# Three-layer model forward pass with latent attention, pooling and gated linear attention

A Trainium2 kernel in raw Bass, and a series of changes to it. Each change is traced through the code, then its result is given.

SP streams the weights in units into two `raw` slots; the Scalar engine rounds each unit into `wh`, and Vector and Pool form the remainder in `wl`, so that PE multiplies with high and low parts through `three`. PE raises `products` once per finished block, and the engines that empty the banks raise `freed`. The weight parts and the DMA loads have semaphores of their own; most other hand-overs between the compute engines go through one step semaphore per engine: `step` counts and names an instruction, and `done` turns a name, with an iteration index inside a `Fori` loop, into a count to wait for. `program` is traced twice with the same `marks`, so that the second pass knows the counts and loop strides of steps that are traced later. The stages run in turn over shared buffers such as `h`, `m`, `uh`, `ul`, `cv` and the two halves of `sq`.

## The inputs

The reference program's inputs, by name, type and shape:

~~~text
x: float32 [1, 256, 1024]
meta_tokens: float32 [16, 1024]
norm_mix_pre: float32 [2, 1024]
norm_mix_post: float32 [2, 1024]
norm_ffn_pre: float32 [2, 1024]
norm_ffn_post: float32 [2, 1024]
mla_w_dqkv: float32 [1, 1024, 672]
mla_q_norm: float32 [1, 384]
mla_w_uq: float32 [1, 384, 1536]
mla_kv_norm: float32 [1, 256]
mla_w_ukv: float32 [1, 256, 2048]
mla_w_o: float32 [1, 1024, 1024]
pool_w_group: float32 [1, 4, 256, 256]
pool_scale: float32 [1, 1024]
ffn_w_up: float32 [2, 1024, 5632]
ffn_conv_w: float32 [2, 3, 5632]
ffn_conv_b: float32 [2, 5632]
ffn_w_down: float32 [2, 2816, 1024]
p_2: float32 [1, 1, 256, 256]
ln1_g_2: float32 [1, 1024]
w_in_2: float32 [1, 1024, 3088]
w_gate_up_2: float32 [1, 16, 256]
b_gate_2: float32 [1, 256]
conv_w_2: float32 [1, 3, 512]
gn_g_2: float32 [1, 128]
w_out_2: float32 [1, 1024, 1024]
ln2_g_2: float32 [1, 1024]
w_gate_upffn_2: float32 [1, 1024, 5632]
w_down_2: float32 [1, 2816, 1024]
ln3_g_2: float32 [1, 1024]
w_ple_gate_2: float32 [1, 1024, 1024]
w_ple_proj_2: float32 [1, 256, 1024]
lnf_g_2: float32 [1024]
~~~

## The kernel

This version passes the check below. Parts that the changes do not touch are left out, as marked.

~~~python
from contextlib import ExitStack
import numpy as np
import concourse.bass as bass
from concourse import mybir
F32 = mybir.dt.float32
F32R = mybir.dt.float32r
I32 = mybir.dt.int32
ALU = mybir.AluOpType
ACT = mybir.ActivationFunctionType
AX = mybir.AxisListType.X
LOOPED = ("e", "fpost0", "fpost1")
P = 128
D = 1024
DC = D // P
META, SEQ = 16, 256
T1 = META + SEQ
FF = 2816
FC = FF // P
NH, NOPE, ROPE, VD = 16, 64, 32, 64
QR, KVR = 384, 256
QC, KC = QR // P, KVR // P
TQ = 96
QT = [(0, 96), (96, 96), (192, 80)]
PTOFF = [0, T1, T1 + 176]
SCALE = float(NOPE + ROPE) ** -0.5
EPS = 1e-6
WINDOWS = (2, 4, 8, 16)
GH, GDK, GDV = 4, 64, 128
FAR, DIAGONAL = 7, 8
LEVEL_ORDER = [DIAGONAL] + list(range(8))
FIRST_LEVEL = LEVEL_ORDER[0]
LEVEL_BEFORE = {b: a for a, b in zip(LEVEL_ORDER, LEVEL_ORDER[1:])}
SLOT = 24 * P
NORM_BANK, R_BANK = 6, 7
PCOLS = {}
def _place(names):
    at = 0
    for name, n in names:
        PCOLS[name] = at
        at += n
    return at
NPAR = _place([("mix_pre0", 8), ("mix_pre1", 8), ("mix_post0", 8), ("mix_post1", 8),
# ... lines 43 to 47 left out
STREAM = [
# ... lines 49 to 61 left out
FIRST_UNIT, FIRST_BLOCK, UNITS, BLOCKS = {}, {}, [], []
# ... lines 63 to 70 left out
BY_NAME = {s[0]: s for s in STREAM}
for _i, _x in enumerate(BLOCKS):
    _x["before"] = next((j for j in range(_i - 1, -1, -1) if BLOCKS[j]["bank"] == _x["bank"]), None)
def vector_cols(n):
    return (3 * UNITS[n]["tiles"] // 4) * P
class Steps:
    def __init__(self, engine, sem, marks):
        self.engine, self.sem, self.marks = engine, sem, marks
        self.n, self.i = 0, None
    def enter(self, label, i):
        self.label, self.i, self.base = label, i, self.n
        self.stride = self.marks.get(("stride", self.engine, label), 1)
    def leave(self, iterations):
        stride = self.n - self.base
        self.marks[("stride", self.engine, self.label)] = stride
        self.n, self.i = self.base + stride * iterations, None
    def step(self, name=None):
        self.n += 1
        if name is not None:
            self.marks[name] = (self.engine, self.n, self.label if self.i is not None else None)
        return self.sem, 1
    def now(self):
        return self.sem, self.n if self.i is None else self.i * self.stride + self.n
def program(nc, dram, marks, final, stop=None):
    ctx = ExitStack()
    with ctx:
        def sb(name, shape, dt=F32, stack=None):
            return (stack or ctx).enter_context(nc.sbuf_tensor(name, shape, dt))
        def sem(name):
            return ctx.enter_context(nc.semaphore(name))
        step_sems = {e: sem(f"{e}_steps") for e in ("vector", "scalar", "pool", "tensor")}
        def done(name, i=None):
            engine, n, loop = marks.get(name, ("scalar", 1, None))
            stride = marks.get(("stride", engine, loop), 1)
            if final and name not in marks and not stop:
                raise KeyError(name)
            return step_sems[engine], n if i is None else i * stride + n
        products = sem("products")
        high_parts, low_parts_v, low_parts_g = sem("high_parts"), sem("low_parts_v"), sem("low_parts_g")
        freed = {"v": sem("freed_v"), "a": sem("freed_a")}
        loaded = [sem("weights_loaded_0"), sem("weights_loaded_1")]
        tables_in = sem("tables_in")
        h_in = [sem(f"h_in_{c}") for c in range(2)]
        p_in = sem("p_in")
        out_written = sem("out_written")
        raw = [sb(f"raw{s}", [P, SLOT]) for s in range(2)]
        wh = [sb(f"w_high{s}", [P, SLOT], F32R) for s in range(2)]
        wl = [sb(f"w_low{s}", [P, SLOT], F32R) for s in range(2)]
        par = sb("par", [P, NPAR])
        ident = sb("ident", [P, P])
        ones = sb("ones", [P, P])
        h = sb("h", [P, DC, T1])
        m = sb("m", [P, DC, T1])
        uh = sb("u_high", [P, DC, T1], F32R)
        ul = sb("u_low", [P, DC, T1], F32R)
        acc = sb("acc", [P, 2, 3 * P])
        sq = sb("sq", [P, 2, T1])
        rows = sb("r_rows", [P, T1])
# ... lines 129 to 131 left out
        ny = sb("norm_y", [P, 8])
        warm = sb("warm", [P, 1])
        psg = sb("pool_gains", [P, 8])
        diag = sb("norm_diag", [P, 8 * P])
# ... lines 136 to 139 left out
        Q = sb("q_heads", [96, NH, T1], stack=mla)
        K = sb("k_heads", [96, NH, T1], stack=mla)
        V = sb("v_tokens", [96, 3, D], stack=mla)
# ... lines 143 to 145 left out
        att = ExitStack()
        rope = sb("rope", [P, 2, T1], stack=att)
        ropeR = sb("rope_r", [P, 2, T1], stack=att)
        ra = sb("rope_a", [P, T1], stack=att)
        rb = sb("rope_b", [P, T1], stack=att)
        kr = sb("k_rope", [P, T1], stack=att)
        cmask = sb("causal", [96, 96], stack=att)
        mx = sb("row_max", [96, 2, 3], stack=att)
        nb = sb("neg_max", [96, 2, 3], stack=att)
        sm = sb("row_sum", [96, 2, 3], stack=att)
        rc = sb("row_inv", [96, 2, 3], stack=att)
        Pp = sb("probs", [96, 2, 560], stack=att)
        PT = sb("probs_t", [96, 2, 528], stack=att)
        att.close()
        pl = ExitStack()
        pa = sb("pool_in", [P, 4, 16 + T1], stack=pl)
        pb = sb("pool_sum", [P, 4, 16 + T1], stack=pl)
        icnt = sb("inv_count", [P, 4, T1], stack=pl)
        pl.close()
        gq = sb("gla_q", [P, 512])
        gk = sb("gla_k", [P, 512])
        pre = sb("gla_pre", [P, 512])
        suf = sb("gla_suf", [P, 512])
        eq = sb("gla_exp_pre", [P, 512])
        ek = sb("gla_exp_suf", [P, 512])
        ql = sb("gla_q_level", [P, 512])
        kl = sb("gla_k_level", [P, 512])
        gv = sb("gla_v", [P, 2, 512])
        Sd = sb("gla_s_diag", [P, 2, 4 * P])
        S01 = sb("gla_s_far", [P, 2, 2 * P])
        lmask = sb("level_masks", [P, 8, P], I32)
        wgu = sb("w_gate_up", [16, 256])
        glr = sb("gate_low_rank", [P, 256])
        bank = [ctx.enter_context(nc.psum_tensor(f"bank{b}", [P, 512], F32)) for b in range(8)]
        def pcol(name, j=0, n=1):
            return par[:, bass.ds(PCOLS[name] + j, n)]
        block = ctx.enter_context(nc.Block())
        @block.sync
        def _(sp):
            sp.dma_start(h[:, 0:4, :], dram["h0"][:, 0:4, :]).then_inc(h_in[0], 16)
            sp.dma_start(h[:, 4:8, :], dram["h0"][:, 4:8, :]).then_inc(h_in[1], 16)
            def slot_free(n):
                sp.wait_ge(high_parts, n - 1)
                sp.wait_ge(low_parts_v, n - 1)
                sp.wait_ge(low_parts_g, n - 1)
            for name, units, tiles, _, _ in STREAM:
                n0, cols, src = FIRST_UNIT[name], tiles * P, dram["w_" + name]
                if units < 8:
                    for u in range(units):
                        n = n0 + u
                        if n >= 2:
                            slot_free(n)
                        sp.dma_start(raw[n % 2][:, 0:cols], src[u, :, :]).then_inc(loaded[n % 2], 16)
                        if n == 0:
                            for dst, key in ((par[:, :], "par"), (ident[:, :], "ident"),
                                             (rope[:, :, :], "rope"), (cmask[:, :], "cmask")):
                                sp.dma_start(dst, dram[key]).then_inc(tables_in, 16)
                else:
                    with sp.Fori(0, units // 2) as i:
                        for k in range(2):
                            n = 2 * i + (n0 + k)
                            slot_free(n)
                            sp.dma_start(raw[(n0 + k) % 2][:, 0:cols], src[2 * i + k, :, :])\
                                .then_inc(loaded[(n0 + k) % 2], 16)
                if name == "down0":
                    sp.wait_ge(*done("att out 7 low"))
                    sp.dma_start(icnt[:, :, :], dram["icnt"]).then_inc(tables_in, 16)
                if name == "down1":
                    sp.wait_ge(*done("pool mixed low 3"))
                    sp.wait_ge(*done("pool mixed high 3"))
                    sp.dma_start(lmask[:, :, :], dram["lmask"]).then_inc(tables_in, 16)
                    sp.dma_start(wgu[:, :], dram["wgu"]).then_inc(tables_in, 16)
                if name == "wout":
                    sp.wait_ge(*done("conv y low 3"))
                    sp.dma_start(cv[:, :, 0:SEQ], dram["p_t"]).then_inc(p_in, 16)
            if stop:
                return
            for c in range(2):
                sp.wait_ge(*done(f"final {4 * c + 3}"))
                sp.dma_start(dram["out"][:, 4 * c:4 * c + 4, :], m[:, 4 * c:4 * c + 4, 0:SEQ])\
                    .then_inc(out_written, 16)
            sp.wait_ge(out_written, 32)
        def through(n):
            return UNITS[n]["first"] + UNITS[n]["blocks"]
        @block.tensor
        def _(pe):
            S = Steps("tensor", step_sems["tensor"], marks)
            def parts_ready(n, i=None):
                at = n + 1 if i is None else 2 * i + (n + 1)
                pe.wait_ge(high_parts, at)
                pe.wait_ge(low_parts_v, at)
                pe.wait_ge(low_parts_g, at)
            def bank_free(b, i=None, stride=0):
                before = BLOCKS[b]["before"]
                if before is not None:
                    x = BLOCKS[before]
                    pe.wait_ge(freed[x["eng"]], x["freed"] if i is None else i * stride + x["freed"])
            def three(out, hi, lo, rhi, rlo, start, stop):
                nc.tensor.matmul(out, hi, rhi, start=start, stop=False)
                nc.tensor.matmul(out, hi, rlo, start=False, stop=False)
                return nc.tensor.matmul(out, lo, rhi, start=False, stop=stop)
            def weights(n, j):
                return wh[n % 2][:, j * P:(j + 1) * P], wl[n % 2][:, j * P:(j + 1) * P]
            def unit(n, T, xs, chunk_ready=None, middle=None, i=None):
                U = UNITS[n]
# ... lines 251 to 265 left out
            def blocks_in_turn(n, T, operands, kc):
                U = UNITS[n]
                parts_ready(n)
                for b in range(U["blocks"]):
                    bank_free(U["first"] + b)
                    for k in range(kc):
                        hi, lo = weights(n, k * U["blocks"] + b)
                        rhi, rlo = operands(b, k)
                        last = three(bank[BLOCKS[U["first"] + b]["bank"]][:, 0:T], hi, lo, rhi, rlo,
                                     k == 0, k == kc - 1)
                    last.then_inc(products, 1)
            def norm_sums(name, after, squares):
                pe.wait_ge(*done(after))
                for c, x in enumerate(squares):
                    last = nc.tensor.matmul(bank[NORM_BANK][:, c:c + 1], x, ones[:, 0:1], start=True, stop=True)
                last.then_inc(*S.step(f"{name} sums"))
            def norm_rows(name, outs):
                pe.wait_ge(*done(f"{name} diagonal"))
                for c, out in enumerate(outs):
                    last = nc.tensor.matmul(out, ones[:, :], diag[:, c * P:c * P + out.shape[1]], start=True, stop=True)
                last.then_inc(*S.step(f"{name} rows"))
            def token_rows(b, n, at=0):
                return [bank[b][:, at + i * P:at + min((i + 1) * P, n)] for i in range(-(-n // P))]
            def u_ready(name):
                def wait(c):
                    i, k = (c // 2, c % 2) if name == "e" and c < DC - 2 else (None, c)
                    pe.wait_ge(*done(f"{name} u high {k}", i))
                    pe.wait_ge(*done(f"{name} u low {k}", i))
                return wait
            def squares(a, n):
                return [acc[:, a, i * P:(i + 1) * P] for i in range(-(-n // P))]
            def ffn_up(l, T, sums_name):
                n0 = FIRST_UNIT[f"up{l}"]
                us = (uh, ul)
                unit(n0, T, us, u_ready(sums_name))
                norm_sums(sums_name, f"{sums_name} squares", squares(0, T))
                unit(n0 + 1, T, us, None, lambda: norm_rows(sums_name, token_rows(R_BANK, T)))
                with pe.Fori(0, (FC - 2) // 2) as i:
                    for k in range(2):
                        unit(n0 + 2 + k, T, us, i=i)
            def ffn_down(l, T):
                n0 = FIRST_UNIT[f"down{l}"]
                def x_ready(j):
                    i, k = (j // 2, j % 2) if j < FC - 2 else (None, j)
                    pe.wait_ge(*done(f"x high {l} {k}", i))
                    pe.wait_ge(*done(f"x low {l} {k}", i))
                unit(n0, T, (xh, xl), x_ready)
                unit(n0 + 1, T, (xh, xl))
                with pe.Fori(0, (DC - 2) // 2) as i:
                    for k in range(2):
                        unit(n0 + 2 + k, T, (xh, xl), i=i)
            pe.wait_ge(*done("constants"))
            n = FIRST_UNIT["dq"]
            pe.wait_ge(tables_in, 64)
            unit(n, T1, (uh, ul), u_ready("a0"))
            norm_sums("a0", "a0 squares", squares(0, T1))
# ... lines 322 to 351 left out
            for s in range(NH + 2):
                if s < NH:
                    X, Y = bank[s % 2], bank[2 + s % 2]
# ... lines 355 to 389 left out
            def att_ready(k):
                pe.wait_ge(*done(f"att out {k} high"))
                pe.wait_ge(*done(f"att out {k} low"))
# ... lines 393 to 408 left out
            for g in range(4):
                pe.wait_ge(*done(f"pool mixed high {g}"))
                pe.wait_ge(*done(f"pool mixed low {g}"))
                for b in range(2 * g, 2 * g + 2):
                    B = UNITS[n]["first"] + b
# ... lines 414 to 429 left out
            def level(l):
                if l == DIAGONAL:
                    pe.wait_ge(freed["v"], BLOCKS[FIRST_BLOCK["gin_k"] + 1]["freed"])
                    pe.wait_ge(*done("gate inputs"))
                else:
                    pe.wait_ge(*done(f"level {l} q"))
# ... lines 436 to 452 left out
            T = SEQ
# ... lines 454 to 457 left out
            pe.wait_ge(freed["v"], BLOCKS[FIRST_BLOCK["gin_a"]]["freed"])
            pe.wait_ge(tables_in, 16 * 7)
            for pair in range(2):
                last = nc.tensor.matmul(bank[6][:, pair * SEQ:(pair + 1) * SEQ], wgu[:, pair * P:(pair + 1) * P],
# ... lines 462 to 484 left out
            level(LEVEL_ORDER[8])
            pe.wait_ge(*done(f"level {LEVEL_ORDER[8]} kept 1"))
            pe.wait_ge(freed["a"], BLOCKS[FIRST_BLOCK["gin_v"] + 3]["freed"])
            for head in range(GH):
                pair, half = head // 2, head % 2
                o = bank[6 + pair]
                at, ch = half * SEQ, slice(head * P, (head + 1) * P)
                nc.tensor.matmul(o[:, at:at + P], gv[:, 0, ch], Sd[:, half, pair * 2 * P:(pair * 2 + 1) * P],
                                 start=True, stop=True)
                nc.tensor.matmul(o[:, at + P:at + 2 * P], gv[:, 0, ch], S01[:, half, pair * P:(pair + 1) * P],
                                 start=True, stop=False)
                last = nc.tensor.matmul(o[:, at + P:at + 2 * P], gv[:, 1, ch],
                                        Sd[:, half, (pair * 2 + 1) * P:(pair * 2 + 2) * P], start=False, stop=True)
            last.then_inc(*S.step("gla out"))
            norm_sums("gn", "gla out squares",
                      [(eq, ek)[c // 4][:, (c % 4) * P:(c % 4 + 1) * P] for c in range(8)])
            norm_rows("gn", [bank[6 + c // 4][:, (c % 4) * P:(c % 4 + 1) * P] for c in range(8)])
            def mix_ready(k):
                kind = "gla mix" if k < 4 else "conv y"
                pe.wait_ge(*done(f"{kind} high {k % 4}"))
                pe.wait_ge(*done(f"{kind} low {k % 4}"))
            for u in range(4):
                unit(FIRST_UNIT["wout"] + u, T, (xh, xl), mix_ready if u == 0 else None)
            for k in range(2):
                pe.wait_ge(*done(f"p high {k}"))
                pe.wait_ge(*done(f"p low {k}"))
            blocks_in_turn(FIRST_UNIT["pproj"], T, lambda b, k: (xh[:, 8 + k, 0:T], xl[:, 8 + k, 0:T]), 2)
            if stop and stop[1] == "gla":
                return
            ffn_up(2, T, "f2")
            ffn_down(2, T)
            n = FIRST_UNIT["pgate"]
            unit(n, T, us, u_ready("e"))
            norm_sums("e", "e squares", squares(0, T))
            unit(n + 1, T, us, None, lambda: norm_rows("e", token_rows(R_BANK, T)))
            unit(n + 2, T, us)
            unit(n + 3, T, us)
            norm_sums("out", "out squares", squares(0, T))
            norm_rows("out", token_rows(R_BANK, T))
        @block.scalar
        def _(act):
            S = Steps("scalar", step_sems["scalar"], marks)
            def high(n, i=None):
                cols, U = UNITS[n]["tiles"] * P, UNITS[n]
                at = 16 * (n // 2 + 1)
                act.wait_ge(loaded[n % 2], at if i is None else 16 * i + at)
                if n >= 2:
                    at = through(n - 2)
                    act.wait_ge(products, at if i is None else i * 2 * UNITS[n - 2]["blocks"] + at)
                nc.scalar.activation(wh[n % 2][:, 0:cols], raw[n % 2][:, 0:cols], ACT.Copy).then_inc(high_parts, 1)
            def block_done(b, i=None, stride=0):
                act.wait_ge(products, b + 1 if i is None else i * stride + (b + 1))
            def square(name, c, src, T, sem_and_1, k=None, i=None):
                if i is not None and name != "e":
                    act.wait_ge(*done(f"{name} acc {k}", i - 1))
                elif i is not None:
                    pass
                elif c >= 2 and name in LOOPED:
                    act.wait_ge(*done(f"{name} acc {c % 2}", (DC - 4) // 2))
                elif c >= 2:
                    act.wait_ge(*done(f"{name} acc {c - 2}"))
                nc.scalar.activation(sq[:, (c if k is None else k) % 2, 0:T], src, ACT.Square).then_inc(*sem_and_1)
            def u_high(name, c, T, t0, gain, k=None, i=None):
                label = c if k is None else k
                if i is not None:
                    act.wait_ge(*done(f"{name} acc {k}", i - 1))
                nc.scalar.activation(uh[:, c, 0:T], h[:, c, t0:t0 + T], ACT.Copy, scale=pcol(gain, c))\
                    .then_inc(*S.step(f"{name} u high {label}"))
                square(name, c, h[:, c, t0:t0 + T], T, S.step(f"{name} sq {label}"), k, i)
            def post(name, c, n, b, gain, k=None, i=None, stride=0, scale=None):
                block_done(b, i, stride)
                nc.scalar.activation(m[:, c, :], bank[BLOCKS[b]["bank"]][:, 0:T1], ACT.Copy, scale=gain)\
                    .then_inc(*S.step())
                if scale is None:
                    square(name, c, bank[BLOCKS[b]["bank"]][:, 0:T1], T1, (freed["a"], 1), k, i)
                else:
                    if c >= 2:
                        act.wait_ge(*done(f"{name} acc {c - 2}"))
                    nc.scalar.activation(sq[:, c % 2, :], bank[BLOCKS[b]["bank"]][:, 0:T1], ACT.Square,
                                         scale=scale).then_inc(freed["a"], 1)
            def ffn_up(l, T, conv):
                n0, b0 = FIRST_UNIT[f"up{l}"], FIRST_BLOCK[f"up{l}"]
                def turn(n, j, k, i=None):
                    for hf in range(2):
                        B = BLOCKS[UNITS[n]["first"] + hf]
                        act.wait_ge(freed["v"], B["freed"] if i is None else 4 * i + B["freed"])
                        if conv:
                            nc.scalar.activation(cv[:, hf, 0:T], ur[:, hf, 2:2 + T], ACT.Identity,
                                                 bias=pcol(f"cb{l}", hf * FC + j),
                                                 scale=pcol(f"cw{l}", (2 * 2 + hf) * FC + j))\
                                .then_inc(*S.step(f"tap 2 {l} {hf} {k}"))
                    if n + 2 < len(UNITS):
                        high(n + 2, i)
                    if conv:
                        act.wait_ge(*done(f"taps {l} 0 {k}", i))
                        nc.scalar.activation(cv[:, 0, 0:T], cv[:, 0, 0:T], ACT.Silu).then_inc(*S.step(f"silu {l} {k}"))
                    else:
                        nc.scalar.activation(cv[:, 0, 0:T], ur[:, 0, 2:2 + T], ACT.Silu)\
                            .then_inc(*S.step(f"silu {l} {k}"))
                    act.wait_ge(*done(f"x full {l} {k}", i))
                    nc.scalar.activation(xh[:, j, 0:T], xf[:, 0:T], ACT.Copy).then_inc(*S.step(f"x high {l} {k}"))
                nc.scalar.activation(warm[:, :], ident[:, 0:1], ACT.Silu).then_inc(*S.step())
                with act.Fori(0, (FC - 2) // 2) as i:
                    S.enter(f"up{l}", i)
                    for k in range(2):
                        turn(n0 + k, 2 * i + k, k, i)
                    S.leave((FC - 2) // 2)
                for j in range(FC - 2, FC):
                    turn(n0 + j, j, j)
            def ffn_down(l):
                n0, b0 = FIRST_UNIT[f"down{l}"], FIRST_BLOCK[f"down{l}"]
                with act.Fori(0, (DC - 2) // 2) as i:
                    S.enter(f"down{l}", i)
                    for k in range(2):
                        high(n0 + k + 2, i)
                        post(f"fpost{l}", 2 * i + k, n0 + k, b0 + k, pcol(f"ffn_post{l}", 2 * i + k), k, i, 2)
                    S.leave((DC - 2) // 2)
                for c in range(DC - 2, DC):
                    high(n0 + c + 2)
                    post(f"fpost{l}", c, n0 + c, b0 + c, pcol(f"ffn_post{l}", c))
            high(0)
            act.wait_ge(tables_in, 64)
            for c in range(DC):
                if c % 4 == 0:
# ... lines 609 to 614 left out
            for j in range(QC + KC):
# ... lines 616 to 619 left out
                if j >= 2:
                    act.wait_ge(*done(f"latent acc {j - 2}"))
                nc.scalar.activation(sq[:, j % 2, :], m[:, j, :], ACT.Square).then_inc(*S.step(f"latent sq {j}"))
            high(n + 4)
# ... lines 624 to 630 left out
            def heads_out(name, dst):
                for b in range(8):
                    block_done(FIRST_BLOCK[name] + b)
                    src = bank[BLOCKS[FIRST_BLOCK[name] + b]["bank"]]
                    nc.scalar.activation(dst[0:64, 2 * b, :], src[0:64, 0:T1], ACT.Copy).then_inc(*S.step())
                    nc.scalar.activation(dst[0:64, 2 * b + 1, :], src[64:128, 0:T1], ACT.Copy)\
                        .then_inc(freed["a"], 1)
# ... lines 638 to 645 left out
            for s in range(NH + 4):
                if s < NH:
# ... lines 648 to 650 left out
                    X, Y = bank[s % 2], bank[2 + s % 2]
# ... lines 652 to 703 left out
            T = SEQ
# ... lines 705 to 712 left out
            act.wait_ge(*done("gate -|x|"))
            nc.scalar.activation(ek[:, :], eq[:, :], ACT.Exp).then_inc(*S.step())
            act.wait_ge(*S.now())
            nc.scalar.activation(ek[:, :], ek[:, :], ACT.Ln, bias=1.0).then_inc(*S.step("gate log"))
            for v in range(2):
                for t in range(2):
# ... lines 719 to 723 left out
            def level_exps(l):
                B = 1 << l
                v = lambda t, side: t[:, :].rearrange("p (n s b) -> p n s b", s=2, b=B)[:, :, side, :]
                act.wait_ge(*done(f"level {l} sums"))
                nc.scalar.activation(v(eq, 1), v(pre, 1), ACT.Exp).then_inc(*S.step(f"level {l} exp q"))
                nc.scalar.activation(v(ek, 0), v(suf, 0), ACT.Exp).then_inc(*S.step(f"level {l} exp k"))
            level_exps(0)
            for v in range(2):
# ... lines 732 to 742 left out
            level_exps(7)
            nc.scalar.activation(m[:, 0:4, 0:T], m[:, 0:4, 0:T], ACT.Silu).then_inc(*S.step("gla gate"))
            act.wait_ge(*done("gla out"))
            for pair in range(2):
# ... lines 747 to 749 left out
                step = S.step("gla out squares")
                nc.scalar.activation((eq, ek)[pair][:, :], src, ACT.Square).then_inc(*step)
            for head in range(GH):
                act.wait_ge(*done(f"gla mix {head}"))
                nc.scalar.activation(xh[:, head, 0:T], m[:, 4 + head, 0:T], ACT.Copy)\
                    .then_inc(*S.step(f"gla mix high {head}"))
            act.wait_ge(p_in, 16)
            for k in range(2):
# ... lines 758 to 796 left out
        def _(dve):
            S = Steps("vector", step_sems["vector"], marks)
            def low(n, i=None):
                cols = vector_cols(n)
                dve.wait_ge(high_parts, n + 1 if i is None else 2 * i + (n + 1))
                nc.vector.tensor_tensor(wl[n % 2][:, 0:cols], raw[n % 2][:, 0:cols],
                                        wh[n % 2][:, 0:cols].bitcast(F32), ALU.subtract).then_inc(low_parts_v, 1)
            def block_done(b, i=None, stride=0):
                dve.wait_ge(products, b + 1 if i is None else i * stride + (b + 1))
            def u_low(name, c, T, t0, gain, k=None, i=None):
                label = c if k is None else k
                dve.wait_ge(*done(f"{name} u high {label}", i))
                nc.vector.scalar_tensor_tensor(ul[:, c, 0:T], h[:, c, t0:t0 + T], pcol(gain, c),
                                               uh[:, c, 0:T].bitcast(F32), ALU.mult, ALU.subtract)\
                    .then_inc(*S.step(f"{name} u low {label}"))
            def norm(name, slices):
                n = slices[-1][1]
# ... lines 814 to 837 left out
            def one(T, a=0):
                return [(a, a + -(-T // P), 1.0 / D)]
            def keep_rows(name, T):
                dve.wait_ge(*done(f"{name} rows"))
                nc.vector.tensor_copy(rows[:, 0:T], bank[R_BANK][:, 0:T]).then_inc(*S.step())
                dve.wait_ge(*S.now())
            def scaled(out, b, sem_and_1, T, i=None, stride=0):
                block_done(b, i, stride)
                nc.vector.tensor_tensor(out, bank[BLOCKS[b]["bank"]][:, 0:T], rows[:, 0:T], ALU.mult)\
                    .then_inc(*sem_and_1)
            def freed_wait(b, i=None):
                dve.wait_ge(freed["v"], BLOCKS[b]["freed"] if i is None else 4 * i + BLOCKS[b]["freed"])
            def add_post(name, nxt, gain, T, t0):
                norm(name, one(T1))
                dve.wait_ge(*done(f"{name} rows"))
                for c in range(DC + 1):
                    if c < DC:
                        nc.vector.tensor_tensor(m[:, c, :], m[:, c, :], bank[R_BANK][:, 0:T1], ALU.mult)\
                            .then_inc(*S.step())
                        dve.wait_ge(*S.now())
                        nc.vector.tensor_tensor(h[:, c, :], h[:, c, :], m[:, c, :], ALU.add)\
                            .then_inc(*S.step(f"{nxt} h {c}"))
                    if c >= 1 and gain is not None:
                        u_low(nxt, c - 1, T, t0, gain)
# ... lines 862 to 900 left out
            def ffn_down_lows(l):
                n0 = FIRST_UNIT[f"down{l}"]
                with dve.Fori(0, (DC - 2) // 2) as i:
                    for k in range(2):
                        low(n0 + k + 2, i)
                for c in range(DC - 2, DC):
                    low(n0 + c + 2)
# ... lines 908 to 910 left out
            nc.vector.memset(sm[:, :, :], 1.0).then_inc(*S.step())
            nc.vector.memset(acc[:, :, :], 0.0).then_inc(*S.step("constants"))
            low(0)
            for c in range(DC):
# ... lines 915 to 1027 left out
            nc.vector.memset(pb[:, :, 0:16], 0.0).then_inc(*S.step())
            dve.wait_ge(tables_in, 80)
            norm("a1", one(T1))
            dve.wait_ge(*done("a1 rows"))
# ... lines 1032 to 1067 left out
            T = SEQ
# ... lines 1069 to 1091 left out
            for t in (suf, ql, kl):
                nc.vector.memset(t[:, :], 0.0).then_inc(*S.step())
            nc.vector.memset(Sd[:, :, :], 0.0).then_inc(*S.step("gate inputs"))
            dve.wait_ge(*done("gate log"))
            nc.vector.scalar_tensor_tensor(pre[:, :], pre[:, :], 0.0, ek[:, :], ALU.min, ALU.subtract)\
# ... lines 1097 to 1101 left out
            def level_operands(l):
                B = 1 << l
# ... lines 1104 to 1106 left out
                dve.wait_ge(*done(f"level {l} exp q"))
                nc.vector.tensor_tensor(v(ql, 1), v(gq, 1), v(eq, 1), ALU.mult).then_inc(*S.step(f"level {l} q"))
                dve.wait_ge(*done(f"level {l} exp k"))
                nc.vector.tensor_tensor(v(kl, 0), v(gk, 0), v(ek, 0), ALU.mult).then_inc(*S.step(f"level {l} k"))
                if l < FAR:
                    nb_ = 2 * SEQ // (2 * B)
# ... lines 1113 to 1117 left out
            def level_kept(l):
                dve.wait_ge(*done(f"level {l} scores"))
                if l == DIAGONAL:
                    dve.wait_ge(*S.now())
                    dve.wait_ge(tables_in, 16 * 7)
                for half in range(2):
                    if l == FAR:
# ... lines 1125 to 1172 left out
            for head in range(GH):
                o = m[:, 4 + head, 0:T]
                nc.vector.scalar_tensor_tensor(o, o, pcol("gn"), m[:, head, 0:T], ALU.mult, ALU.mult)\
                    .then_inc(*S.step(f"gla mix {head}"))
            for head in range(GH):
                dve.wait_ge(*done(f"gla mix high {head}"))
                nc.vector.tensor_tensor(xl[:, head, 0:T], m[:, 4 + head, 0:T], xh[:, head, 0:T].bitcast(F32),
                                        ALU.subtract).then_inc(*S.step(f"gla mix low {head}"))
            for k in range(2):
                dve.wait_ge(*done(f"p high {k}"))
                nc.vector.tensor_tensor(xl[:, 8 + k, 0:T], cv[:, k, 0:T], xh[:, 8 + k, 0:T].bitcast(F32), ALU.subtract)\
                    .then_inc(*S.step(f"p low {k}"))
            def add_block(c, b, i=None, stride=0):
                block_done(b, i, stride)
                nc.vector.tensor_tensor(h[:, c, META:T1], h[:, c, META:T1], bank[BLOCKS[b]["bank"]][:, 0:T], ALU.add)\
                    .then_inc(freed["v"], 1)
# ... lines 1189 to 1228 left out
            for c in range(DC):
                nc.vector.scalar_tensor_tensor(m[:, c, 0:T], h[:, c, META:T1], pcol("lnf", c), bank[R_BANK][:, 0:T],
                                               ALU.mult, ALU.mult).then_inc(*S.step(f"final {c}"))
        @block.gpsimd
        def _(pool):
            S = Steps("pool", step_sems["pool"], marks)
            def low(n, i=None):
                at = slice(vector_cols(n), UNITS[n]["tiles"] * P)
                pool.wait_ge(high_parts, n + 1 if i is None else 2 * i + (n + 1))
                nc.gpsimd.tensor_tensor(wl[n % 2][:, at], raw[n % 2][:, at], wh[n % 2][:, at].bitcast(F32),
                                        ALU.subtract).then_inc(low_parts_g, 1)
            def clear(after, T=T1):
                pool.wait_ge(*done(f"{after} sums"))
                nc.gpsimd.memset(acc[:, 0, 0:T], 0.0).then_inc(*S.step())
            def add_square(name, c, T, ready, a=0, k=None, last=DC - 1):
                label = c if k is None else k
                pool.wait_ge(*ready)
                pool.wait_ge(*S.now())
                step = S.step(f"{name} squares" if k is None and c == last else f"{name} acc {label}")
                nc.gpsimd.tensor_tensor(acc[:, a, 0:T], acc[:, a, 0:T], sq[:, label % 2, 0:T], ALU.add).then_inc(*step)
            def evac(b, i=None, stride=0):
                return freed["a"], (BLOCKS[b]["freed"] if i is None else i * stride + BLOCKS[b]["freed"])
            def up_lows(l):
                n0 = FIRST_UNIT[f"up{l}"]
                with pool.Fori(0, (FC - 2) // 2) as i:
                    for k in range(2):
                        low(n0 + k + 2, i)
                for j in range(FC - 2, FC):
                    low(n0 + j + 2)
            def down(l):
                n0, b0, name = FIRST_UNIT[f"down{l}"], FIRST_BLOCK[f"down{l}"], f"fpost{l}"
                with pool.Fori(0, (DC - 2) // 2) as i:
                    S.enter(f"down{l}", i)
                    for k in range(2):
                        low(n0 + k + 2, i)
                        add_square(name, 2 * i + k, T1, evac(b0 + k, i, 2), k=k)
                    S.leave((DC - 2) // 2)
                for c in range(DC - 2, DC):
                    low(n0 + c + 2)
                    add_square(name, c, T1, evac(b0 + c))
# ... lines 1269 to 1276 left out
            for j in range(QC + KC):
# ... lines 1278 to 1282 left out
                a = 0 if j < QC else 1
                nc.gpsimd.tensor_tensor(acc[:, a, 0:T1], acc[:, a, 0:T1], sq[:, j % 2, 0:T1], ALU.add).then_inc(*step)
            for n in range(4, 9):
                low(n)
# ... lines 1287 to 1321 left out
            T = SEQ
# ... lines 1323 to 1354 left out
def _tiles(w, nb, order="kb"):
    kc, units = w.shape[0] // P, w.shape[1] // (nb * P)
    return np.ascontiguousarray(w.reshape(kc, P, units, nb * P).transpose(2, 1, 0, 3)).reshape(units, P, kc * nb * P)
def _columns(v):
    return np.ascontiguousarray(v.reshape(-1, P).T)
def _layout(x):
# ... lines 1361 to 1371 left out
    a["w_dkr"] = _tiles(dqkv[:, np.r_[np.tile(krope, 4), np.tile(krope[swap], 4)]], 2)
# ... lines 1373 to 1384 left out
    pw = f("pool_w_group")[0]
    a["w_pool"] = np.ascontiguousarray(pw.reshape(4, 2, P, 2, P).transpose(2, 0, 1, 3, 4)).reshape(1, P, 16 * P)
    for l, up, down in ((0, f("ffn_w_up")[0], f("ffn_w_down")[0]), (1, f("ffn_w_up")[1], f("ffn_w_down")[1]),
                        (2, f("w_gate_upffn_2")[0], f("w_down_2")[0])):
        a[f"w_up{l}"] = np.ascontiguousarray(up.reshape(DC, P, 2, FC, P).transpose(3, 1, 0, 2, 4)).reshape(FC, P, 16 * P)
        a[f"w_down{l}"] = _tiles(down, 1)
    gin = f("w_in_2")[0]
    o = np.cumsum([0, 256, 256, 512, 512, 16, 512, 512, 512])
    a["w_gin_a"] = _tiles(gin[:, np.r_[np.tile(np.arange(o[4], o[5]), 8), o[0]:o[1]]], 3)
# ... lines 1394 to 1407 left out
    par.update(q_norm=f("mla_q_norm")[0], kv_norm=f("mla_kv_norm")[0], pool_scale=f("pool_scale")[0],
               ln1=f("ln1_g_2")[0], ln2=f("ln2_g_2")[0], ln3=f("ln3_g_2")[0], lnf=f("lnf_g_2"),
               b_gate=f("b_gate_2")[0], conv2=f("conv_w_2")[0], gn=f("gn_g_2")[0])
    a["par"] = np.ascontiguousarray(np.concatenate([_columns(par[name]) for name in PCOLS], axis=1))
    a["ident"] = np.eye(P, dtype=np.float32)
    inv = (1.0 / (np.float32(10000.0) ** (np.arange(0, ROPE, 2, dtype=np.float32) / ROPE))).astype(np.float32)
    ang = (np.arange(T1, dtype=np.float32)[:, None] * inv[None, :]).astype(np.float32)
    cos, sin = np.cos(ang).T, np.sin(ang).T
    a["rope"] = np.ascontiguousarray(np.stack([np.tile(cos, (8, 1)), np.tile(np.concatenate([-sin, sin]), (4, 1))], axis=1)
                                     .astype(np.float32))
    q, k = np.indices((96, 96))
    a["cmask"] = np.where(q >= k, 0.0, -1e30).astype(np.float32)
    count = np.stack([1.0 / np.minimum(np.arange(1, T1 + 1), w) for w in WINDOWS]).astype(np.float32)
    a["icnt"] = np.ascontiguousarray(np.broadcast_to(count, (P, 4, T1)))
    s, t = np.indices((P, P))
    masks = [(s >> (l + 1) == t >> (l + 1)) & ((s >> l) % 2 == 0) & ((t >> l) % 2 == 1) for l in range(7)] + [s == t]
    a["lmask"] = np.ascontiguousarray(np.stack(masks, axis=1).astype(np.int32))
    return a
def _build(arrays, stop=None):
    import concourse.bacc as bacc
    marks = {}
    for final in (False, True):
        nc = bacc.Bacc("TRN2", target_bir_lowering=False, num_devices=1)
        dram = {name: nc.dram_tensor(f"{name}_dram", a.shape, mybir.dt.from_np(a.dtype), kind="ExternalInput").ap()
                for name, a in arrays.items()}
        dram["out"] = nc.dram_tensor("out_dram", (P, DC, SEQ), F32, kind="ExternalOutput").ap()
        program(nc, dram, marks, final, stop)
    return nc
def kernel(**inputs):
    from concourse.bass_utils import run_bass_kernel_spmd
    arrays = _layout(inputs)
    nc = _build(arrays)
    r = run_bass_kernel_spmd(nc, [{f"{name}_dram": a for name, a in arrays.items()}], core_ids=[0])
    out = np.asarray(r.results[0]["out_dram"])
    return np.ascontiguousarray(out.transpose(2, 1, 0).reshape(1, SEQ, D))
~~~

## The check

Each version is built for the chip and then run in the instruction-level simulator with its race detector on. The run must end, and the outputs must be finite and agree with the reference within bounds. A version can fail by a data race (a PSUM bank conflict among them), a semaphore race, a deadlock, NaN or inf, wrong values, a read of memory that it has not written, or a refusal by the build. The simulator fills memory that was never written with NaN and refuses most reads of bytes that still belong to an earlier tile.

## Change 1, to the kernel above

~~~diff
--- before.py
+++ after.py
@@ -535,10 +535,8 @@
             def block_done(b, i=None, stride=0):
                 act.wait_ge(products, b + 1 if i is None else i * stride + (b + 1))
             def square(name, c, src, T, sem_and_1, k=None, i=None):
-                if i is not None and name != "e":
+                if i is not None:
                     act.wait_ge(*done(f"{name} acc {k}", i - 1))
-                elif i is not None:
-                    pass
                 elif c >= 2 and name in LOOPED:
                     act.wait_ge(*done(f"{name} acc {c % 2}", (DC - 4) // 2))
                 elif c >= 2:
@@ -546,8 +544,6 @@
                 nc.scalar.activation(sq[:, (c if k is None else k) % 2, 0:T], src, ACT.Square).then_inc(*sem_and_1)
             def u_high(name, c, T, t0, gain, k=None, i=None):
                 label = c if k is None else k
-                if i is not None:
-                    act.wait_ge(*done(f"{name} acc {k}", i - 1))
                 nc.scalar.activation(uh[:, c, 0:T], h[:, c, t0:t0 + T], ACT.Copy, scale=pcol(gain, c))\
                     .then_inc(*S.step(f"{name} u high {label}"))
                 square(name, c, h[:, c, t0:t0 + T], T, S.step(f"{name} sq {label}"), k, i)
~~~

The looped `e` squares now wait in `square` for the previous iteration's `e acc {k}`, and the same wait ahead of the `uh` write in `u_high` is removed. Two things are to be checked: whether every looped write of `sq` follows the Pool's read of that half of `sq` one iteration earlier, and whether every write of `uh[:, c, 0:T]` follows the last earlier read of those bytes without the removed wait.

`square` writes `sq[:, k % 2, 0:T]`, and in the `e` loop `k` is 0 or 1, so each half is rewritten every iteration. The Pool reads half `k` in `add_square`, whose instruction carries the step `e acc {k}`. The wait now stands directly before the Square: `done(f"{name} acc {k}", i - 1)` is `(i - 1) * stride + n`, the Pool's count once iteration `i - 1` has read half `k`. For `i = 0`, the `f2` reads are over, since PE waits for `f2 squares` within `up2` and the Scalar has awaited later `up2` products.

`uh[:, c, 0:T]` is indexed by `c`, so no two `e` iterations share bytes. Its earlier readers are the `up2` matmuls and the `f2` subtraction in `u_low`, which `u_ready("f2")` makes PE await. In the last `turn` of `up2`, `high(n + 2)` waits until `products` reaches `through(n)`. The Trainium skill's page "TensorE: Matmul & The Clock Gate" states that matmuls complete in program order, so every such read precedes any `e` Copy.

Verdict: it passes the check.

Result: the version passed the check.

## Change 2, on top of change 1

~~~diff
--- before.py
+++ after.py
@@ -497,7 +497,7 @@
                                         Sd[:, half, (pair * 2 + 1) * P:(pair * 2 + 2) * P], start=False, stop=True)
             last.then_inc(*S.step("gla out"))
             norm_sums("gn", "gla out squares",
-                      [(eq, ek)[c // 4][:, (c % 4) * P:(c % 4 + 1) * P] for c in range(8)])
+                      [m[:, head, i * P:(i + 1) * P] for head in range(GH) for i in range(2)])
             norm_rows("gn", [bank[6 + c // 4][:, (c % 4) * P:(c % 4 + 1) * P] for c in range(8)])
             def mix_ready(k):
                 kind = "gla mix" if k < 4 else "conv y"
@@ -524,6 +524,9 @@
         @block.scalar
         def _(act):
             S = Steps("scalar", step_sems["scalar"], marks)
+            def apart(i):
+                if i is not None:
+                    act.wait_ge(tables_in, 64)
             def high(n, i=None):
                 cols, U = UNITS[n]["tiles"] * P, UNITS[n]
                 at = 16 * (n // 2 + 1)
@@ -541,14 +544,17 @@
                     act.wait_ge(*done(f"{name} acc {c % 2}", (DC - 4) // 2))
                 elif c >= 2:
                     act.wait_ge(*done(f"{name} acc {c - 2}"))
+                apart(i)
                 nc.scalar.activation(sq[:, (c if k is None else k) % 2, 0:T], src, ACT.Square).then_inc(*sem_and_1)
             def u_high(name, c, T, t0, gain, k=None, i=None):
                 label = c if k is None else k
+                apart(i)
                 nc.scalar.activation(uh[:, c, 0:T], h[:, c, t0:t0 + T], ACT.Copy, scale=pcol(gain, c))\
                     .then_inc(*S.step(f"{name} u high {label}"))
                 square(name, c, h[:, c, t0:t0 + T], T, S.step(f"{name} sq {label}"), k, i)
             def post(name, c, n, b, gain, k=None, i=None, stride=0, scale=None):
                 block_done(b, i, stride)
+                apart(i)
                 nc.scalar.activation(m[:, c, :], bank[BLOCKS[b]["bank"]][:, 0:T1], ACT.Copy, scale=gain)\
                     .then_inc(*S.step())
                 if scale is None:
@@ -565,6 +571,7 @@
                         B = BLOCKS[UNITS[n]["first"] + hf]
                         act.wait_ge(freed["v"], B["freed"] if i is None else 4 * i + B["freed"])
                         if conv:
+                            apart(i)
                             nc.scalar.activation(cv[:, hf, 0:T], ur[:, hf, 2:2 + T], ACT.Identity,
                                                  bias=pcol(f"cb{l}", hf * FC + j),
                                                  scale=pcol(f"cw{l}", (2 * 2 + hf) * FC + j))\
@@ -578,6 +585,7 @@
                         nc.scalar.activation(cv[:, 0, 0:T], ur[:, 0, 2:2 + T], ACT.Silu)\
                             .then_inc(*S.step(f"silu {l} {k}"))
                     act.wait_ge(*done(f"x full {l} {k}", i))
+                    apart(i)
                     nc.scalar.activation(xh[:, j, 0:T], xf[:, 0:T], ACT.Copy).then_inc(*S.step(f"x high {l} {k}"))
                 nc.scalar.activation(warm[:, :], ident[:, 0:1], ACT.Silu).then_inc(*S.step())
                 with act.Fori(0, (FC - 2) // 2) as i:
~~~

The `gn` `norm_sums` now takes its operands from `m[:, head, ...]` instead of `eq` and `ek`, and a new `apart` puts a wait on `tables_in` before several looped activations. Two things are to be checked: whether `m[:, 0:4, 0:SEQ]` holds the squares of the `gla out` result when `norm_sums` reads it, and whether `tables_in` has reached 64 independently of the Scalar engine at every `apart` wait.

Under the step `gla gate` the Scalar writes `m[:, 0:4, 0:T]` with `ACT.Silu` of itself. After `done("gla out")` it writes the squares to `(eq, ek)[pair][:, :]` under `gla out squares`. PE's `norm_sums` waits for `gla out squares`, a later count of `scalar_steps` than `gla gate`, so its read of `m` is ordered, and the eight slices have the shape of the eight slices of `eq` and `ek`. Their content is the silu of the gate: the Vector's `gla mix` line afterwards multiplies by `m[:, head, 0:T]` as that gate.

`tables_in` gains 16 from each of the four loads that SP issues at `n == 0`, with no wait on the Scalar, 64 in all. The Scalar waits for 64 after `high(0)`, and the count only rises, so every `apart` wait passes.

The matmuls against `ones` therefore sum gate values where sums of squares belong. The `gn` rows scale each head's tokens by a number unrelated to their mean square, and `gla mix` carries that into `xh` and the output projection.

Verdict: it gives wrong values.

Result: the version gave wrong values.

~~~text
output 0 (1, 256, 1024): relative error 9.698e-01 (under 2e-2 is asked for); farthest at (0, 163, 292): 1.018723487854004 for -3.7877039909362793
~~~

## Change 3, to the kernel above

This one passes the check and is taken as given; some later changes start from it.

~~~diff
--- before.py
+++ after.py
@@ -5,6 +5,7 @@
 F32 = mybir.dt.float32
 F32R = mybir.dt.float32r
 I32 = mybir.dt.int32
+U8 = mybir.dt.uint8
 ALU = mybir.AluOpType
 ACT = mybir.ActivationFunctionType
 AX = mybir.AxisListType.X
@@ -173,7 +174,7 @@
         gv = sb("gla_v", [P, 2, 512])
         Sd = sb("gla_s_diag", [P, 2, 4 * P])
         S01 = sb("gla_s_far", [P, 2, 2 * P])
-        lmask = sb("level_masks", [P, 8, P], I32)
+        lmask = sb("level_masks", [P, 8, P], U8)
         wgu = sb("w_gate_up", [16, 256])
         glr = sb("gate_low_rank", [P, 256])
         bank = [ctx.enter_context(nc.psum_tensor(f"bank{b}", [P, 512], F32)) for b in range(8)]
@@ -583,7 +584,6 @@
                             .then_inc(*S.step(f"silu {l} {k}"))
                     act.wait_ge(*done(f"x full {l} {k}", i))
                     nc.scalar.activation(xh[:, j, 0:T], xf[:, 0:T], ACT.Copy).then_inc(*S.step(f"x high {l} {k}"))
-                nc.scalar.activation(warm[:, :], ident[:, 0:1], ACT.Silu).then_inc(*S.step())
                 with act.Fori(0, (FC - 2) // 2) as i:
                     S.enter(f"up{l}", i)
                     for k in range(2):
@@ -1421,7 +1421,7 @@
     a["icnt"] = np.ascontiguousarray(np.broadcast_to(count, (P, 4, T1)))
     s, t = np.indices((P, P))
     masks = [(s >> (l + 1) == t >> (l + 1)) & ((s >> l) % 2 == 0) & ((t >> l) % 2 == 1) for l in range(7)] + [s == t]
-    a["lmask"] = np.ascontiguousarray(np.stack(masks, axis=1).astype(np.int32))
+    a["lmask"] = np.ascontiguousarray(np.stack(masks, axis=1).astype(np.uint8))
     return a
 def _build(arrays, stop=None):
     import concourse.bacc as bacc
~~~

## Change 4, on top of change 3

~~~diff
--- before.py
+++ after.py
@@ -88,7 +88,7 @@
     def step(self, name=None):
         self.n += 1
         if name is not None:
-            self.marks[name] = (self.engine, self.n, self.label if self.i is not None else None)
+            self.marks[name] = (self.engine, self.n, 0 if self.i is None else self.stride)
         return self.sem, 1
     def now(self):
         return self.sem, self.n if self.i is None else self.i * self.stride + self.n
@@ -101,8 +101,7 @@
             return ctx.enter_context(nc.semaphore(name))
         step_sems = {e: sem(f"{e}_steps") for e in ("vector", "scalar", "pool", "tensor")}
         def done(name, i=None):
-            engine, n, loop = marks.get(name, ("scalar", 1, None))
-            stride = marks.get(("stride", engine, loop), 1)
+            engine, n, stride = marks.get(name, ("scalar", 1, 0))
             if final and name not in marks and not stop:
                 raise KeyError(name)
             return step_sems[engine], n if i is None else i * stride + n
@@ -498,7 +497,7 @@
                                         Sd[:, half, (pair * 2 + 1) * P:(pair * 2 + 2) * P], start=False, stop=True)
             last.then_inc(*S.step("gla out"))
             norm_sums("gn", "gla out squares",
-                      [(eq, ek)[c // 4][:, (c % 4) * P:(c % 4 + 1) * P] for c in range(8)])
+                      [m[:, head, i * P:(i + 1) * P] for head in range(GH) for i in range(2)])
             norm_rows("gn", [bank[6 + c // 4][:, (c % 4) * P:(c % 4 + 1) * P] for c in range(8)])
             def mix_ready(k):
                 kind = "gla mix" if k < 4 else "conv y"
@@ -536,10 +535,8 @@
             def block_done(b, i=None, stride=0):
                 act.wait_ge(products, b + 1 if i is None else i * stride + (b + 1))
             def square(name, c, src, T, sem_and_1, k=None, i=None):
-                if i is not None and name != "e":
+                if i is not None:
                     act.wait_ge(*done(f"{name} acc {k}", i - 1))
-                elif i is not None:
-                    pass
                 elif c >= 2 and name in LOOPED:
                     act.wait_ge(*done(f"{name} acc {c % 2}", (DC - 4) // 2))
                 elif c >= 2:
~~~

`step` now records a stride number that `done` uses directly, the `gn` `norm_sums` reads `m` instead of `eq` and `ek`, and looped `e` squares gain an `e acc {k}` wait. Two things are to be checked: whether the stride stored in `marks` is the loop's true stride whenever the final pass's `done` reads it, and whether `m[:, head, ...]` holds the squares that `norm_sums` must sum.

`_build` traces `program` twice with one `marks`. In the first pass `enter` finds no stride entry, so `self.stride` is 1 and `step` records 1 for every looped name; `leave` learns the true stride only afterwards. The second pass re-records a name only when its own engine's block is traced, and the Vector block follows the Scalar block. The `taps` steps are the Vector's, since neither the Scalar's `turn` nor the Pool's `up_lows` records them. While the Scalar block is traced, the Vector's `taps {l} 0 {k}` still carries 1, and `done(f"taps {l} 0 {k}", i)` gives `n + i`.

In `up0` at `i = 1`, `k = 0`, the wait asks for `n + 1`. In iteration 0 the Scalar already awaited `taps 0 0 1`, recorded at `n + 1` or above, so the wait passes at once. The `ACT.Identity` write of `cv[:, 0, 0:T]` has just been issued, and the in-place `ACT.Silu` reads those bytes with neither that write nor the Vector's taps awaited.

`m[:, head, ...]` holds the silu written under `gla gate`, while the squares lie in `eq` and `ek`: a second fault. `up0` runs long before the `gn` sums, so the race on `cv` is met first.

Verdict: it fails with a data race.

Result: the version failed with a data race.

~~~text
RaceCondition: Single-core race (core 0)
READ(conv_out) without proper synchronization with prior op WRITE(conv_out) which is Activation instruction #187, but this READ is only synchronized with Activation instructions through #186.
Prior Instruction I-4999 : ACT Activation out=[dt.float32@conv_out_set:[[544, 128], [1, 272]]] in=[dt.float32@conv_in_set+2:[[548, 128], [1, 272]], dt.float32@par_set:R[Activation_tmp_4991][[476, 128], [1, 1]], dt.float32@par_set:R[Activation_tmp_4997][[476, 128], [1, 1]], 0] func=ActivationFunctionType.Identity  update:S[scalar_steps]++1
Current Instruction I-5030 : ACT Activation wait:S[vector_steps]>=R[Activation_tmp_5027] out=[dt.float32@conv_out_set:[[544, 128], [1, 272]]] in=[dt.float32@conv_out_set:[[544, 128], [1, 272]], 0, 1, 0] func=ActivationFunctionType.Silu  update:S[scalar_steps]++1
~~~

## Change 5, on top of change 3

~~~diff
--- before.py
+++ after.py
@@ -536,10 +536,8 @@
             def block_done(b, i=None, stride=0):
                 act.wait_ge(products, b + 1 if i is None else i * stride + (b + 1))
             def square(name, c, src, T, sem_and_1, k=None, i=None):
-                if i is not None and name != "e":
+                if i is not None:
                     act.wait_ge(*done(f"{name} acc {k}", i - 1))
-                elif i is not None:
-                    pass
                 elif c >= 2 and name in LOOPED:
                     act.wait_ge(*done(f"{name} acc {c % 2}", (DC - 4) // 2))
                 elif c >= 2:
@@ -547,8 +545,6 @@
                 nc.scalar.activation(sq[:, (c if k is None else k) % 2, 0:T], src, ACT.Square).then_inc(*sem_and_1)
             def u_high(name, c, T, t0, gain, k=None, i=None):
                 label = c if k is None else k
-                if i is not None:
-                    act.wait_ge(*done(f"{name} acc {k}", i - 1))
                 nc.scalar.activation(uh[:, c, 0:T], h[:, c, t0:t0 + T], ACT.Copy, scale=pcol(gain, c))\
                     .then_inc(*S.step(f"{name} u high {label}"))
                 square(name, c, h[:, c, t0:t0 + T], T, S.step(f"{name} sq {label}"), k, i)
@@ -584,6 +580,7 @@
                             .then_inc(*S.step(f"silu {l} {k}"))
                     act.wait_ge(*done(f"x full {l} {k}", i))
                     nc.scalar.activation(xh[:, j, 0:T], xf[:, 0:T], ACT.Copy).then_inc(*S.step(f"x high {l} {k}"))
+                nc.scalar.activation(warm[:, :], ident[:, 0:1], ACT.Silu).then_inc(*S.step())
                 with act.Fori(0, (FC - 2) // 2) as i:
                     S.enter(f"up{l}", i)
                     for k in range(2):
~~~

The looped `e acc {k}` wait moves from `u_high` into `square`, and the `warm` Silu activation with its step returns to the Scalar `ffn_up`. Two things are to be checked: whether each looped write of `sq` and of `uh` follows the last earlier read of the same bytes, and whether every wait on `scalar_steps` counts the step of the restored `warm` activation.

In the `e` loop, iteration `i` rewrites the half of `sq` that the Pool's `add_square` read in iteration `i - 1` under the step `e acc {k}`. `square` now waits for that count, `(i - 1) * stride + n`, directly ahead of the write. For `i = 0` the `f2` reads of `sq` are over, because PE waits for `f2 squares` within `up2` and the Scalar has awaited later `up2` products. The Copy before it writes `uh[:, c, 0:T]`, a column of its own for each `c`. Earlier readers of it are the `f2` `u_low`, awaited by PE through `u_ready`, and the `up2` matmuls. The last `turn` of `up2` calls `high(n + 2)`, which waits for `products` to reach `through(n)`, and the Trainium skill's page "TensorE: Matmul & The Clock Gate" has matmuls complete in program order.

The `warm` activation takes `S.step()` before `S.enter(f"up{l}", i)`. `self.n` and `scalar_steps` both rise by one, so `base` and all later records move with the semaphore. `done` reads those records, `S.now()` reads `self.n`, and both passes make the same calls. Its input `ident` is covered by the Scalar's wait for 64 on `tables_in`.

Verdict: it passes the check.

Result: the version passed the check.

## Change 6, to the kernel above

~~~diff
--- before.py
+++ after.py
@@ -87,7 +87,7 @@
     def step(self, name=None):
         self.n += 1
         if name is not None:
-            self.marks[name] = (self.engine, self.n, self.label if self.i is not None else None)
+            self.marks[name] = (self.engine, self.n, 0 if self.i is None else self.stride)
         return self.sem, 1
     def now(self):
         return self.sem, self.n if self.i is None else self.i * self.stride + self.n
~~~

`step` now stores 0 or the current `self.stride` as the third field of a mark, where it stored `None` or the loop's label; `done` is unchanged. Two things are to be checked: whether the key `("stride", engine, loop)` that `done` builds from that field finds the stride written by `leave`, and whether looped waits such as `done(f"x high {l} {k}", i)` name the count of their own iteration's step.

`leave` stores a loop's stride under `("stride", self.engine, self.label)`, where labels are strings such as `up0`. `done` looks up `("stride", engine, loop)`, and `loop` is now a number, so `marks.get` falls back to 1. Every `done` call with an iteration index `i` asks for `n + i`.

In the Scalar's `conv` loop a turn makes four steps: `tap 2` for `hf` 0 and 1, `silu`, `x high`. Two turns make a stride of 8. For `i = 9`, `done(f"x high {l} {k}", i)` asks for `n + 9`, where that iteration's step is `n + 72`.

The shortfall is met earlier, inside `up0`. The Vector writes `ur` through `scaled`; the Scalar waits for `freed["v"]`, writes `cv` from `ur` and steps `tap 2 0 0 0`, which hands `cv` to the Vector for the other taps of `ur`. At `i = 1` that step is `n + 8`, but a wait on it asks for `n + 1`, given by iteration 0's `tap 2 0 1 0`. The Vector then reads `ur` with its own write unconfirmed.

Verdict: it fails with a data race.

Result: the version failed with a data race.

~~~text
RaceCondition: Single-core race (core 0)
READ(conv_in) without proper synchronization with prior op WRITE(conv_in) which is DVE instruction #390, but this READ is only synchronized with DVE instructions through #389.
Prior Instruction I-6552 : DVE TensorTensor wait:S[products]>=R[DVE_tmp_6549] out=[dt.float32@conv_in_set+2:[[548, 128], [1, 272]]] in=[dt.float32@bank3_set:[[512, 128], [1, 272]], dt.float32@r_rows_set:[[272, 128], [1, 272]]] op=AluOpType.mult  update:S[freed_v]++1
[cut]
~~~

## Change 7, to the kernel above

~~~diff
--- before.py
+++ after.py
@@ -546,8 +546,6 @@
                 nc.scalar.activation(sq[:, (c if k is None else k) % 2, 0:T], src, ACT.Square).then_inc(*sem_and_1)
             def u_high(name, c, T, t0, gain, k=None, i=None):
                 label = c if k is None else k
-                if i is not None:
-                    act.wait_ge(*done(f"{name} acc {k}", i - 1))
                 nc.scalar.activation(uh[:, c, 0:T], h[:, c, t0:t0 + T], ACT.Copy, scale=pcol(gain, c))\
                     .then_inc(*S.step(f"{name} u high {label}"))
                 square(name, c, h[:, c, t0:t0 + T], T, S.step(f"{name} sq {label}"), k, i)
~~~

The wait for the previous iteration's `e acc {k}` at the head of `u_high` is removed, and `square` is left as it was. Two things are to be checked: whether the looped `e` write of `sq[:, k % 2, 0:T]` is still ordered after the Pool's `add_square` read of the earlier value, and whether the write of `uh[:, c, 0:T]` is still ordered after its earlier readers.

A looped `e` call of `u_high` now issues the Copy and goes straight to `square` with `k` and `i`. There `if i is not None and name != "e"` is false and `elif i is not None:` takes `pass`, so the Square is issued with no Pool count awaited. `u_ready` shows the loop's extent: `c` from 0 to 5, two per iteration. `sq` has two halves, so `c = 2` writes the half that `c = 0` wrote. The Pool reads that half in `add_square`, after its own waits on `ready` and `S.now()`, and only then steps `e acc 0`. The Scalar can write `c = 2`'s squares while that read is pending, so the write of `sq` races the Pool's read.

`uh[:, c, 0:T]` is a separate column for each `c`. Its earlier readers belong to `f2` and `up2`, and the last `turn` of `up2` calls `high(n + 2)`, which waits for `products` to reach `through(n)`. Matmuls complete in program order, so `uh` is safe and the race on `sq` alone remains.

Verdict: it fails with a data race.

Result: the version failed with a data race.

~~~text
RaceCondition: Single-core race (core 0)
WRITE(sq) without proper synchronization with prior op READ(sq) which is Pool instruction #214, but this WRITE is only synchronized with Pool instructions through #213.
Prior Instruction I-8461 :  PL TensorTensor wait:S[pool_steps]>=R[Pool_tmp_8458] out=[dt.float32@acc_set:[[768, 128], [1, 256]]] in=[dt.float32@acc_set:[[768, 128], [1, 256]], dt.float32@sq_set:[[544, 128], [1, 256]]] op=AluOpType.add  update:S[pool_steps]++1
Current Instruction I-5833 : ACT Activation out=[dt.float32@sq_set:[[544, 128], [1, 256]]] in=[dt.float32@h_set:R[Activation_tmp_5820][[2176, 128], [1, 256]], 0, 1, 0] func=ActivationFunctionType.Square  update:S[scalar_steps]++1
~~~
